# A change to a kernel

A Trainium2 kernel in raw Bass for eight cores. Each change is traced through the code before it is run; then its result is given, and at the end why.

## The reference

~~~python
import jax, jax.numpy as jnp
from jax import lax
import numpy as np
D_MODEL = 1024
BATCH = 4
SEQ = 8192
DEPTH = 1
ATT_HEADS = 8
ATT_KV_HEADS = 2
ATT_HEAD_DIM = 64
WINDOW = 128
ATT_BLOCK = 128
RET_HEADS = 4
RET_QK_DIM = 64
RET_V_DIM = 128
RET_CHUNK = 128
ROT_BASE = 10000.0
ATT_WIDTH = ATT_HEADS * ATT_HEAD_DIM
ATT_KV_WIDTH = ATT_KV_HEADS * ATT_HEAD_DIM
RET_QK_WIDTH = RET_HEADS * RET_QK_DIM
RET_WIDTH = RET_HEADS * RET_V_DIM
MIX_WIDTH = ATT_WIDTH + RET_WIDTH
IN_SPLITS = (ATT_WIDTH, ATT_KV_WIDTH, ATT_KV_WIDTH, ATT_WIDTH,
             RET_QK_WIDTH, RET_QK_WIDTH, RET_WIDTH, RET_WIDTH)
IN_WIDTH = sum(IN_SPLITS)
RMS_EPS = 1e-6
GN_EPS = 1e-6
NEG_INF = -1e30
kernel_name = "hymba_swa_sink_retention_hybrid"
def rmsnorm(x, g):
    xf = x.astype(jnp.float32)
    y = xf * lax.rsqrt(jnp.mean(xf * xf, axis=-1, keepdims=True) + RMS_EPS)
    return (y * g.astype(jnp.float32)).astype(x.dtype)
def sliding_window_attention(q, k, v, sinks):
    B, S = q.shape[0], q.shape[1]
    N = S // ATT_BLOCK
    G = ATT_HEADS // ATT_KV_HEADS
    q = q.reshape(B, N, ATT_BLOCK, ATT_KV_HEADS, G, ATT_HEAD_DIM)
    k = k.reshape(B, N, ATT_BLOCK, ATT_KV_HEADS, ATT_HEAD_DIM)
    v = v.reshape(B, N, ATT_BLOCK, ATT_KV_HEADS, ATT_HEAD_DIM)
    def with_prev(t):
        prev = jnp.concatenate([jnp.zeros_like(t[:, :1]), t[:, :-1]], axis=1)
        return jnp.concatenate([prev, t], axis=2)
    kk, vv = with_prev(k), with_prev(v)
    scale = ATT_HEAD_DIM ** -0.5
    s = jnp.einsum('bnqhgd,bnkhd->bnhgqk', q, kk).astype(jnp.float32) * scale
    qi = jnp.arange(ATT_BLOCK)[:, None]
    kj = jnp.arange(2 * ATT_BLOCK)[None, :]
    diff = qi + ATT_BLOCK - kj
    band = (diff >= 0) & (diff < WINDOW)
    in_cur = kj >= ATT_BLOCK
    blk = jnp.arange(N)[:, None, None]
    valid = band[None] & ((blk > 0) | in_cur[None])
    s = jnp.where(valid[None, :, None, None], s, NEG_INF)
    sink = jnp.broadcast_to(
        sinks.astype(jnp.float32).reshape(ATT_KV_HEADS, G)[None, None, :, :, None, None],
        s.shape[:-1] + (1,))
    p = jax.nn.softmax(jnp.concatenate([s, sink], axis=-1), axis=-1)[..., :-1]
    o = jnp.einsum('bnhgqk,bnkhd->bnqhgd', p.astype(v.dtype), vv)
    return o.reshape(B, S, ATT_WIDTH)
def rotate_pairs(t, cos, sin):
    B, S, H, D = t.shape
    tf = t.astype(jnp.float32).reshape(B, S, H, D // 2, 2)
    a, b = tf[..., 0], tf[..., 1]
    c, s = cos[None, :, None, :], sin[None, :, None, :]
    out = jnp.stack([a * c - b * s, a * s + b * c], axis=-1)
    return out.reshape(B, S, H, D).astype(t.dtype)
def retention(q, k, v, gn_gain):
    B, S = q.shape[0], q.shape[1]
    C = RET_CHUNK
    N = S // C
    pos = jnp.arange(S, dtype=jnp.float32)
    theta = 1.0 / (ROT_BASE ** jnp.linspace(0.0, 1.0, RET_QK_DIM // 2, dtype=jnp.float32))
    ang = pos[:, None] * theta[None, :]
    cos, sin = jnp.cos(ang), jnp.sin(ang)
    q = rotate_pairs(q, cos, sin)
    k = rotate_pairs(k, cos, sin) * (RET_QK_DIM ** -0.5)
    log_gamma = jnp.log(1.0 - 2.0 ** (-5.0 - jnp.arange(RET_HEADS, dtype=jnp.float32)))
    idx = jnp.arange(C, dtype=jnp.float32)
    rel = idx[:, None] - idx[None, :]
    decay_in = jnp.where(rel >= 0, jnp.exp(log_gamma[:, None, None] * jnp.maximum(rel, 0.0)), 0.0)
    k_dec = jnp.exp(log_gamma[:, None] * (C - 1 - idx)[None, :])
    q_dec = jnp.exp(log_gamma[:, None] * (idx + 1)[None, :])
    chunk_decay = jnp.exp(log_gamma * C)
    q = q.reshape(B, N, C, RET_HEADS, RET_QK_DIM)
    k = k.reshape(B, N, C, RET_HEADS, RET_QK_DIM)
    v = v.reshape(B, N, C, RET_HEADS, RET_V_DIM)
    sc = jnp.einsum('bnchd,bnmhd->bnhcm', q, k) * decay_in[None, None]
    o_inner = jnp.einsum('bnhcm,bnmhe->bnche', sc, v)
    kv_chunk = jnp.einsum('bnmhd,bnmhe,hm->bnhde', k, v, k_dec).astype(jnp.float32)
    def step(state, kv):
        return state * chunk_decay[None, :, None, None] + kv, state
    init = jnp.zeros((B, RET_HEADS, RET_QK_DIM, RET_V_DIM), jnp.float32)
    _, prev = lax.scan(step, init, jnp.moveaxis(kv_chunk, 1, 0))
    prev = jnp.moveaxis(prev, 0, 1)
    o_cross = jnp.einsum('bnchd,bnhde,hc->bnche', q, prev, q_dec)
    o = (o_inner + o_cross).astype(jnp.float32).reshape(B, S, RET_HEADS, RET_V_DIM)
    mu = jnp.mean(o, axis=-1, keepdims=True)
    var = jnp.mean(jnp.square(o - mu), axis=-1, keepdims=True)
    o = (o - mu) * lax.rsqrt(var + GN_EPS)
    o = o.reshape(B, S, RET_WIDTH) * gn_gain.astype(jnp.float32)
    return o.astype(v.dtype)
def setup_inputs(seed: int = 0) -> dict:
    key = jax.random.key(seed)
    ks = jax.random.split(key, 8)
    x = jax.random.normal(ks[0], (BATCH, SEQ, D_MODEL), jnp.float32)
    norm_g = 1.0 + 0.02 * jax.random.normal(ks[1], (DEPTH, D_MODEL), jnp.float32)
    w_in = jax.random.normal(ks[2], (DEPTH, D_MODEL, IN_WIDTH), jnp.float32) * D_MODEL ** -0.5
    att_sinks = 0.5 * jax.random.normal(ks[3], (DEPTH, ATT_HEADS), jnp.float32)
    ret_gn_g = 1.0 + 0.02 * jax.random.normal(ks[4], (DEPTH, RET_WIDTH), jnp.float32)
    w_out = jax.random.normal(ks[5], (DEPTH, MIX_WIDTH, D_MODEL), jnp.float32) * MIX_WIDTH ** -0.5
    final_g = 1.0 + 0.02 * jax.random.normal(ks[6], (D_MODEL,), jnp.float32)
    return {"x": x, "norm_g": norm_g, "w_in": w_in, "att_sinks": att_sinks,
            "ret_gn_g": ret_gn_g, "w_out": w_out, "final_g": final_g}
def reference(x, norm_g, w_in, att_sinks, ret_gn_g, w_out, final_g):
    B, S = x.shape[0], x.shape[1]
    cuts = np.cumsum(IN_SPLITS)[:-1].tolist()
    for l in range(DEPTH):
        h = rmsnorm(x, norm_g[l])
        proj = jnp.einsum('bsd,de->bse', h, w_in[l])
        aq, ak, av, az, rq, rk, rv, rz = jnp.split(proj, cuts, axis=-1)
        a = sliding_window_attention(
            aq.reshape(B, S, ATT_HEADS, ATT_HEAD_DIM),
            ak.reshape(B, S, ATT_KV_HEADS, ATT_HEAD_DIM),
            av.reshape(B, S, ATT_KV_HEADS, ATT_HEAD_DIM),
            att_sinks[l]) * jax.nn.silu(az)
        r = retention(
            rq.reshape(B, S, RET_HEADS, RET_QK_DIM),
            rk.reshape(B, S, RET_HEADS, RET_QK_DIM),
            rv.reshape(B, S, RET_HEADS, RET_V_DIM),
            ret_gn_g[l]) * jax.nn.silu(rz)
        mix = jnp.concatenate([a, r], axis=-1)
        x = x + jnp.einsum('bse,ed->bsd', mix, w_out[l])
    return rmsnorm(x, final_g)
~~~

## The kernel

This version passes the check below. Parts that the changes do not touch are left out, as marked.

~~~python
import math
from contextlib import ExitStack
import numpy as np
import ml_dtypes
import concourse.bass as bass
import concourse.mybir as mybir
from concourse.bass_utils import run_bass_kernel_spmd
F32 = mybir.dt.float32
BF16 = mybir.dt.bfloat16
AF = mybir.ActivationFunctionType
ALU = mybir.AluOpType
AX = mybir.AxisListType
D = 1024
NCORES = 8
SEQ = 8192
HALF = SEQ // 2
CH = 128
RMS_EPS = 1e-6
# ... lines 19 to 26 stand in the diff
NX = 7
NTB = 5
# ... lines 29 to 43 stand in the diff
       "pv", "orr", "kv", "o0", "o1", "mt"]
)
class Passed:
    def __init__(self, e):
        self.e = e
        self.level = {}
    def wait_ge(self, sem, n):
        if n > self.level.get(sem.name, 0):
            self.e.wait_ge(sem, n)
            self.level[sem.name] = n
def build_program(NP, NM):
# ... lines 55 to 59 left out
    x_d = dram("x_all", [NT * CH, D], F32)
    cs_d = dram("cs_pre", [128, NP * 64], F32)
# ... lines 62 to 67 left out
    fg_d = dram("fg_rep", [128, D], F32)
    gn_d = dram("gn_col", [128, 4], F32)
    snk_d = dram("sinks_rep", [128, 8], F32)
    msk_d = dram("masks", [128, 512], BF16)
    cz_d = dram("causal01", [128, 512], F32)
    cd_d = dram("cdtab", [128, 256], F32)
    idb_d = dram("ident_bf", [128, 128], BF16)
    out_d = dram("out", [NM * CH, D], F32, kind="ExternalOutput")
    def sb(name, shape, dt):
        return es.enter_context(nc.sbuf_tensor(name, list(shape), dt))
    def slots(name, n, shape, dt):
        return [sb(f"{name}{i}", shape, dt) for i in range(n)]
    Wa = sb("Wa", [128, 8, WA], BF16)
    Wb = sb("Wb", [128, 8, WB], BF16)
# ... lines 82 to 84 left out
    fg_rep = sb("fg_rep_s", [128, D], F32)
    gn_col = sb("gn_col_s", [128, 8], F32)
    sinks = sb("sinks_s", [128, 8], F32)
    negsinkmax = sb("negsinkmax", [128, 1], F32)
    masks = sb("masks_s", [128, 512], BF16)
    causal = sb("causal_s", [128, 512], F32)
    cdtab = sb("cdtab_s", [128, 256], F32)
    ident_bf = sb("ident_bf_s", [128, 128], BF16)
    neghalf = sb("neghalf", [128, 8], F32)
    cst = sb("cst", [128, 8], F32)
    sinkmax = sb("sinkmax", [128, 1], F32)
    ones_bf = sb("ones_bf", [128, 128], BF16)
    sinks2 = sb("sinks2", [128, 8], F32)
    wstage = slots("wstage", NST, [128, WP], F32)
    xs = slots("xs", NX, [128, DE], F32)
    tb_all = sb("tb", [128, NTB * 512], F32)
    tb = [tb_all[:, i * 512:(i + 1) * 512] for i in range(NTB)]
    junk = sb("junk", [128, DE], BF16)
    stat = slots("stat", 4, [128, 4], F32)
    hm = slots("hh", 2, [128, D], BF16)
    hT = slots("hT", 2, [128, D], BF16)
    aqT = slots("aqT", 2, [128, 512], BF16)
    kTa = [[sb(f"kTa{i}_{g}", [128, 128], BF16) for g in range(2)] for i in range(NKV)]
    Vaug = slots("Vaug", NKV, [128, 2, 65], BF16)
    rotu = sb("rotu0", [128, 512], F32)
    rotw = sb("rotw0", [128, 512], F32)
    qkp_all = sb("qkp", [128, 2 * 1024 + 128], BF16)
    qkp = [qkp_all[:, i * 1024:(i + 1) * 1024] for i in range(2)]
    qkT = slots("qkT", 2, [128, 8, 128], BF16)
    rv = slots("rv", 3, [128, 512], BF16)
# ... lines 115 to 120 stand in the diff
    sqk = sb("sqk0", [128, 128], BF16)
    Mq = slots("Mq", 2, [128, 2], F32)
    Mk = slots("Mk", 3, [128, 2], F32)
    tmpc = slots("tmpc", 2, [128, 8], F32)
    negC = slots("negC", 2, [128, 2], F32)
    osq = sb("osq0", [128, 4, 132], F32)
    esk = slots("esk", 2, [128, 8], F32)
    scD = slots("scD", 2, [128, 512], BF16)
    Sst = sb("Sst", [128, 2, 128], F32)
# ... lines 130 to 132 left out
    gg = sb("gg0", [128, 512], F32)
    mix = slots("mix", 2, [128, D], BF16)
    mixT = slots("mixT", 2, [128, D], BF16)
# ... lines 136 to 138 left out
    NHS = len(ring)
    ring = [ring[(i - NP) % NHS] for i in range(NHS)]
    Gbf, GT = yy[0][:, 0:D].bitcast(BF16), yy[1][:, 0:D].bitcast(BF16)
    def hh(c):
        return ring[c % NHS] if c < NP else hm[(c - NP) % 2]
# ... lines 144 to 146 left out
    def ring_bank(j, k):
        return bank[RING[(2 * j + k) % 4]]
# ... lines 149 to 153 left out
    block = es.enter_context(nc.Block())
    def tbx(c):
        return (4, 0, 1, 2, 3)[(c - NP) % NTB]
    def hte_dve(c):
# ... lines 158 to 163 stand in the diff
        w = Passed(e)
# ... lines 165 to 171 stand in the diff
        def load_w(n):
            st, q, _ = w_piece(n)
            if n >= NST:
                free_stage(n - NST)
# ... lines 176 to 182 stand in the diff
                e.dma_start(out=st[:, 0:D], in_=wo_d[kb * 128:(kb + 1) * 128, :]).then_inc(q, 16)
        def free_stage(n):
# ... lines 185 to 194 stand in the diff
                w.wait_ge(s["wo"], n - 18 + 1)
        def load_tb(c):
            if c < NP + NTB:
                if c > NP:
                    w.wait_ge(s["rotw"], NP // 2 - 4 + c - NP)
# ... lines 200 to 236 stand in the diff
            e.dma_start_transpose(out=hT[c % 2][:].rearrange("p (k t) -> p k t", k=8), in_=hh(c)[:]).then_inc(s[f"th{c % 2}"], 16)
        def qk_transposed(m):
            w.wait_ge(s["qkb"], NP // 2 + m + 1)
            if m >= 2:
# ... lines 241 to 248 left out
        def store(m):
            w.wait_ge(s["fin"], m + 1)
            e.dma_start(out=out_d[m * CH:(m + 1) * CH, :], in_=yy[m % 2][:, 0:D]).then_inc(s[f"st{m % 2}"], 16)
        qk_transposed(0)
        rows_transposed(NP + 2)
        for n in range(20, 26):
            load_w(n)
# ... lines 256 to 275 left out
        e.wait_ge(s["st0"], 16 * n0)
        e.wait_ge(s["st1"], 16 * (NM - 1 - n0))
        e.wait_ge(s["sl0"], 16)
        e.wait_ge(s["sl1"], 16)
    def pe_program(e):
        w = Passed(e)
        def rows_of(c):
            if c < NP + NPE:
                w.wait_ge(s["hTe_d"], n_hte(c, True))
                w.wait_ge(s["hTe_a"], n_hte(c, False))
            else:
                w.wait_ge(s[f"th{c % 2}"], 16 * ((c - NP - NPE) // 2 + 1))
        def by_token(out, W, w0, n, c):
            for kb in range(8):
                last = e.matmul(out, lhsT=hT[c % 2][:, kb * 128:(kb + 1) * 128], rhs=W[:, kb, w0:w0 + n],
                                start=(kb == 0), stop=(kb == 7))
            return last
        def by_feature(out, W, w0, c):
            for kb in range(8):
                last = e.matmul(out, lhsT=W[:, kb, w0:w0 + 128], rhs=hT[c % 2][:, kb * 128:(kb + 1) * 128],
# ... lines 296 to 302 stand in the diff
            if c == 0:
                w.wait_ge(s["ident"], 16)
            pb = bank[c % 2].bitcast(BF16)
            for kb in range(8):
                last = e.transpose(pb[:, kb * 128:(kb + 1) * 128], hh(c)[:, kb * 128:(kb + 1) * 128], ident_bf[:])
            last.then_inc(s["tp"], 1)
        def prefix_keys(c):
            b = bank[RING[2 + (c // 2) % 2]]
            rows_of(c)
            if c == 0:
# ... lines 313 to 319 stand in the diff
                for half in range(2):
                    last = e.matmul(bank[3 + j * 2 + half],
                                    lhsT=qk_pre[(c // 2) % 4][:, (c % 2) * 256 + j * 128:(c % 2) * 256 + (j + 1) * 128],
                                    rhs=hh(c)[:, half * 512:(half + 1) * 512], start=(c == 0), stop=(c == NP - 1))
            last.then_inc(s["g"], 1)
        def key_value(c, b, done):
            by_feature(b[:, 0:128], Wa, A_AK, c)
            by_token(b[:, 128:256], Wa, A_AV, 128, c).then_inc(done, 1)
        for i in range(NP + 1):
            if i >= 5:
                prefix_state(i - 5)
# ... lines 331 to 337 stand in the diff
        transposes(NP + 1)
        def project(j):
# ... lines 340 to 351 stand in the diff
                w.wait_ge(s["rotw"], NP // 2)
                e.matmul(bank[7][:, 0:128], lhsT=ones_bf[:], rhs=sqk[:], start=True, stop=True).then_inc(s["nkp"], 1)
                rows_of(NP + 1)
# ... lines 355 to 368 stand in the diff
            elif j <= 3:
                w.wait_ge(s["Mk"], j + 1)
            else:
                w.wait_ge(s["yy1"], j - 3)
            by_token(ring_bank(j, 3), Wa, A_RV, 512, c).then_inc(s["rvp"], 1)
            w.wait_ge(s["sqq"], j + 1)
            e.matmul(ring_bank(j, 4)[:, 0:512], lhsT=ones_bf[:], rhs=sqq[:], start=True, stop=True).then_inc(s["nq"], 1)
# ... lines 376 to 381 stand in the diff
            by_token(ring_bank(j, 6), Wb, B_AZ, 512, c).then_inc(s["az"], 1)
            w.wait_ge(s["rv"], j + 1)
            by_token(ring_bank(j, 7), Wb, B_RZ, 512, c).then_inc(s["rz"], 1)
        def scores(m):
            x, y = pairs(m)
            w.wait_ge(s["aqT"], m + 1)
            for blk, first in ((0, x), (1, y)):
                slot = (NP + m - 1 + blk) % NKV
                if blk == 0:
                    if m == 0:
                        w.wait_ge(s["gte_d"], 1)
# ... lines 393 to 396 left out
                else:
                    w.wait_ge(s["kT"], 2 * (m + 2))
                    if m == 0:
                        w.wait_ge(s["s0"], 2)
# ... lines 401 to 404 left out
                for g in range(2):
# ... lines 406 to 408 left out
                    last = e.matmul(b, lhsT=kTa[slot][g][:], rhs=aqT[m % 2][:], start=not masked, stop=True)
                last.then_inc(s["sc0"] if blk == 0 else s["sc1"], 1)
        def retention_scores(m):
# ... lines 412 to 414 left out
            for j in range(2):
                for r in range(2):
                    q = r * 2 + j
                    last = e.matmul(b[:, q * 128:(q + 1) * 128], lhsT=qkT[m % 2][:, r * 4 + 2 + j, :],
                                    rhs=qkT[m % 2][:, r * 4 + j, :], start=True, stop=True)
            last.then_inc(s["scT"], 1)
        def values(m):
# ... lines 422 to 424 left out
            for g in range(2):
                for j in range(4):
                    for blk in range(2):
                        last = e.matmul(pair[:, g * 512 + j * 65:g * 512 + (j + 1) * 65],
# ... lines 429 to 431 left out
        def retention_out(m):
# ... lines 433 to 435 left out
            for j in range(2):
                for r in range(2):
# ... lines 438 to 441 left out
                    last = e.matmul(o, lhsT=qkT[m % 2][:, r * 4 + j, :], rhs=Sbf[m % 2][:, j, :], start=False, stop=True)
            last.then_inc(s["orr"], 1)
        def state(m):
            b = bank[pairs(m)[0] + 1]
            for j in range(2):
                for r in range(2):
                    q = r * 2 + j
                    last = e.matmul(b[:, j * 128:(j + 1) * 128],
# ... lines 450 to 452 left out
        def output(m):
# ... lines 454 to 458 left out
            for half in range(2):
# ... lines 460 to 468 left out
                for kb in range(8):
                    last = e.matmul(b, lhsT=mixT[m % 2][:, kb * 128:(kb + 1) * 128],
                                    rhs=Wo[:, kb, half * 512:(half + 1) * 512], start=(kb == 0), stop=(kb == 7))
                last.then_inc(s["o0"] if half == 0 else s["o1"], 1)
        def first_state_transposes():
            for j in range(2):
                w.wait_ge(s["gbf_a"], 2)
                w.wait_ge(s["gbf_d"], 2)
                pb = bank[3 + j].bitcast(BF16)
                for kb in range(8):
                    last = e.transpose(pb[:, kb * 128:(kb + 1) * 128],
                                       Gbf[:, j * 1024 + kb * 128:j * 1024 + (kb + 1) * 128], ident_bf[:])
                last.then_inc(s["gt"], 1)
        def first_state():
            for j in range(2):
                w.wait_ge(s["gte_d"] if j == 0 else s["gte_a"], 1)
                for kb in range(8):
                    last = e.matmul(bank[5][:, j * 256:(j + 1) * 256],
                                    lhsT=GT[:, j * 1024 + kb * 128:j * 1024 + (kb + 1) * 128],
                                    rhs=Wa[:, kb, A_RV:A_RV + 512].rearrange("p (r j e) -> p j r e", r=2, j=2)[:, j],
                                    start=(kb == 0), stop=(kb == 7))
            last.then_inc(s["gf"], 1)
# ... lines 491 to 496 stand in the diff
            if t == 0:
                project(1)
                first_state()
# ... lines 500 to 518 left out
        for kb in range(8):
            last = e.transpose(pb[:, kb * 128:(kb + 1) * 128], mix[m % 2][:, kb * 128:(kb + 1) * 128], ident_bf[:])
        last.then_inc(s["mt"], 1)
        output(NM - 1)
# ... lines 523 to 542 stand in the diff
                w.wait_ge(s[f"th{c % 2}"], 16 * ((c - 2 - NP - NPE) // 2 + 1))
            e.activation(out=hh(c)[:], in_=xs[c % NX][:, 0:D], func=AF.Copy, scale=stat[c % 4][:, 2:3]).then_inc(s["hh_a"], 1)
        def evict_rows(c):
            w.wait_ge(s["tp"], c + 1)
            if c >= 2:
                w.wait_ge(s["kp"], c - 1)
            e.activation(out=hT[c % 2][:], in_=bank[c % 2].bitcast(BF16)[:, 0:1024], func=AF.Copy).then_inc(s["hTe_a"], 1)
        def cast_keys(n):
            st, q, v = w_piece(n)
            w.wait_ge(q, v)
# ... lines 553 to 570 stand in the diff
            if kb < 4:
                e.activation(out=Wo[:, kb, :], in_=st[:, 0:D], func=AF.Copy).then_inc(s["wo"], 1)
            else:
                w.wait_ge(s["gnc"], 1)
                e.activation(out=Wo[:, kb, :], in_=st[:, 0:D], func=AF.Copy, scale=gn_col[:, kb:kb + 1]).then_inc(s["wo"], 1)
        def evict_queries(j):
            b = ring_bank(j, 0)
            w.wait_ge(s["aq"], j + 1)
            e.activation(out=aqT[j % 2][:], in_=b, func=AF.Copy).then_inc(s["aqT"], 1)
            e.activation(out=sqq[:], in_=b, func=AF.Square).then_inc(s["sqq"], 1)
        def evict_values(c, b):
            w.wait_ge(s["kT"], 2 * (c - NP + 2))
            e.activation(out=Vaug[c % NKV][:, :, 0:64], in_=b[:, 128:256].rearrange("p (g d) -> p g d", g=2),
                         func=AF.Copy).then_inc(s["va"], 1)
            e.activation(out=sqk[:], in_=b[:, 0:128], func=AF.Square).then_inc(s["sqk"], 1)
        def evict_rv(j):
            w.wait_ge(s["rvp"], j + 1)
            e.activation(out=rv[j % 3][:], in_=ring_bank(j, 3), func=AF.Copy).then_inc(s["rv"], 1)
        def gates(j):
            for gi in range(2):
                w.wait_ge(s["az"] if gi == 0 else s["rz"], j + 1)
                e.activation(out=gate[j % 2][:, gi * 512:(gi + 1) * 512], in_=ring_bank(j, 6 + gi), func=AF.Tanh,
                             scale=0.5).then_inc(s["tanh"], 1)
        def exponentials(m, blk):
            w.wait_ge(s["sc0"] if blk == 0 else s["sc1"], m + 1)
            w.wait_ge(s["negC"], m + 1)
            e.activation(out=PT[m % 2][blk][:], in_=two(pairs(m)[blk]), func=AF.Exp, bias=negC[m % 2][:, 0:1],
                         scale=ATT_SCALE).then_inc(s["exp0"] if blk == 0 else s["exp1"], 1)
        def sink(m):
            if m == 0:
                w.wait_ge(s["sk1"], 1)
            e.activation(out=esk[m % 2][:], in_=sinks2[:], func=AF.Exp, bias=negC[m % 2][:, 0:1], scale=1.0).then_inc(s["esk"], 1)
# ... lines 603 to 608 left out
        def state(m):
            if m == 0:
                w.wait_ge(s["s0"], 2)
            else:
                w.wait_ge(s["sst"], 2 * m)
            e.activation(out=Sbf[m % 2][:], in_=Sst[:], func=AF.Copy).then_inc(s["sbf"], 1)
        def square_y(m):
            w.wait_ge(s["yy1"], m + 1)
            if m >= 1:
                w.wait_ge(s["sqy"], m)
            w.wait_ge(s["sqx"], min(NT, NP + m + 6) if m < NM - 6 else NT)
            e.activation(out=junk[:, 0:D + 1], in_=yy[m % 2][:, 0:D + 1], func=AF.Square,
# ... lines 621 to 628 stand in the diff
            if not hte_dve(i):
# ... lines 630 to 637 stand in the diff
        rows(NP + NPE)
# ... lines 639 to 644 stand in the diff
            e.activation(out=Gbf[:, 2 * i * 512:(2 * i + 1) * 512], in_=bank[3 + 2 * i], func=AF.Copy).then_inc(s["gbf_a"], 1)
        gates(0)
        cast_out(0)
        evict_queries(1)
        w.wait_ge(s["gt"], 2)
        e.activation(out=GT[:, 1024:2048], in_=bank[4].bitcast(BF16)[:, 0:1024], func=AF.Copy).then_inc(s["gte_a"], 1)
        w.wait_ge(s["akav"], 2)
        evict_values(NP + 1, ring_bank(1, 1))
        for kb in range(1, 4):
            cast_out(kb)
        for t in range(NM):
# ... lines 656 to 669 left out
            if c < NT:
                rows(c)
# ... lines 672 to 681 left out
            elif t == 2:
                w.wait_ge(s["late5"], 16)
                e.activation(out=fg_rep[:], in_=fg_rep[:], func=AF.Copy, scale=math.sqrt(D)).then_inc(s["fgs"], 1)
        for m in range(NM - 3, NM):
            square_y(m)
# ... lines 687 to 697 stand in the diff
                w.wait_ge(s["kp"], c - 1)
            if c == NP + 1:
# ... lines 700 to 706 stand in the diff
            if kb >= 1:
                w.wait_ge(s["wv"], kb)
            e.tensor_reduce(out=vmean[:], in_=v, axis=AX.X, op=ALU.add).then_inc(s["rvsum"], 1)
            w.wait_ge(s["gs"], 1)
            w.wait_ge(s["rvsum"], kb + 1)
            e.tensor_scalar(out=vmean[:], in0=vmean[:], scalar1=col, scalar2=1.0 / 128, op0=ALU.mult,
                            op1=ALU.mult).then_inc(s["rvmean"], 1)
            w.wait_ge(s["rvmean"], kb + 1)
            e.scalar_tensor_tensor(out=Wa[:, kb, 0:512].rearrange("p (h e) -> p h e", h=4), in0=v, scalar=col,
                                   in1=vmean[:].unsqueeze(2).to_broadcast([128, 4, 128]), op0=ALU.mult,
                                   op1=ALU.subtract).then_inc(s["wv"], 1)
        def rotation(n, b, t3, u4, w4, outs, split):
# ... lines 719 to 721 left out
            w.wait_ge(s["qkb"], n)
            e.tensor_tensor(out=u4, in0=src, in1=cC.unsqueeze(2).to_broadcast([128, 8, 2, 32]), op=ALU.mult).then_inc(s["rotu"], 1)
            e.tensor_tensor(out=w4, in0=src, in1=cS.unsqueeze(2).to_broadcast([128, 8, 2, 32]), op=ALU.mult).then_inc(s["rotw"], 1)
            w.wait_ge(s["rotw"], n + 1)
            e.tensor_tensor(out=outs[0], in0=split(u4[:, :, 0, :]), in1=split(w4[:, :, 1, :]), op=ALU.subtract).then_inc(s["qka"], 1)
            e.tensor_tensor(out=outs[1], in0=split(w4[:, :, 0, :]), in1=split(u4[:, :, 1, :]), op=ALU.add).then_inc(s["qkb"], 1)
# ... lines 728 to 743 left out
                e.tensor_copy(out=kTa[c % NKV][g][g * 64:(g + 1) * 64, :], in_=b[g * 64:(g + 1) * 64, 0:128]).then_inc(s["kT"], 1)
# ... lines 745 to 748 left out
            e.tensor_reduce(out=Mq[j % 2][:, 0:1], in_=ring_bank(j, 4)[:, 0:512], axis=AX.X, op=ALU.max).then_inc(s["Mq"], 1)
# ... lines 750 to 825 left out
        def retention_mix(m):
            w.wait_ge(s["gpow"], m + 1)
            w.wait_ge(s["gg"], m + 1)
            e.tensor_tensor(out=mix[m % 2][:, 512:1024].rearrange("p (h e) -> p h e", h=4),
                            in0=gg[:].rearrange("p (h e) -> p h e", h=4),
                            in1=gns[m % 2][:, 8:12].unsqueeze(2).to_broadcast([128, 4, 128]), op=ALU.mult).then_inc(s["mixr"], 1)
        def residual(m):
            for half in range(2):
                w.wait_ge(s["o0"] if half == 0 else s["o1"], m + 1)
                if m >= 2:
                    w.wait_ge(s[f"st{m % 2}"], 16 * (m // 2))
                e.tensor_tensor(out=yy[m % 2][:, half * 512:(half + 1) * 512], in0=ring_bank(m + 3, 8 + half),
                                in1=xs[(NP + m) % NX][:, half * 512:(half + 1) * 512], op=ALU.add).then_inc(
                                    s["yy0"] if half == 0 else s["yy1"], 1)
        def finish(m):
            w.wait_ge(s["ypow"], m + 1)
            if m == 0:
                w.wait_ge(s["fgs"], 1)
            y = yy[m % 2]
            for a, z in ((0, D),) if m < NM - 1 else ((0, 512), (512, D)):
                e.scalar_tensor_tensor(out=y[:, a:z], in0=y[:, a:z], scalar=stat2[m % 2][:, 2:3], in1=fg_rep[:, a:z],
# ... lines 847 to 863 stand in the diff
        w.wait_ge(s["late0"], 16)
        e.tensor_scalar(out=gn_col[:, 4:8], in0=gn_col[:, 0:4], scalar1=0.5 * math.sqrt(128.0), scalar2=None,
                        op0=ALU.mult).then_inc(s["gnc"], 1)
        w.wait_ge(s["late1"], 16)
        e.tensor_scalar(out=sinks2[:], in0=sinks[:], scalar1=math.log(2.0), scalar2=None, op0=ALU.add).then_inc(s["sk1"], 1)
        e.tensor_reduce(out=sinkmax[:], in_=sinks[:], axis=AX.X, op=ALU.max).then_inc(s["sk2"], 1)
        w.wait_ge(s["sk2"], 1)
        e.tensor_scalar(out=negsinkmax[:], in0=sinkmax[:], scalar1=-1.0, scalar2=None, op0=ALU.mult).then_inc(s["sk3"], 1)
# ... lines 872 to 874 left out
        evict_keys(NP, ring_bank(0, 1))
        rotate_main(0)
        for i in range(2):
            w.wait_ge(s["g"], NP)
            e.tensor_copy(out=Gbf[:, (2 * i + 1) * 512:(2 * i + 2) * 512], in_=bank[4 + 2 * i]).then_inc(s["gbf_d"], 1)
# ... lines 880 to 887 left out
        e.tensor_copy(out=GT[:, 0:1024], in_=bank[3].bitcast(BF16)[:, 0:1024]).then_inc(s["gte_d"], 1)
# ... lines 889 to 938 left out
    def pool_program(e):
        w = Passed(e)
        e.memset(neghalf[:], -0.5)
        for x in xs[:-1]:
            e.memset(x[:, D:D + 1], math.sqrt(D * RMS_EPS))
        e.memset(xs[-1][:, D:D + 1], math.sqrt(D * RMS_EPS)).then_inc(s["ebias"], 1)
# ... lines 945 to 948 left out
                e.memset(kTa[i][g][:], 0.0)
            e.memset(Vaug[i][:], 2.0)
        for y in yy:
# ... lines 952 to 976 stand in the diff
            w.wait_ge(s["exp0"] if blk == 0 else s["exp1"], m + 1)
            sgn, op = (1, ALU.is_gt) if blk == 0 else (-1, ALU.is_ge)
            p = PT[m % 2][blk][:]
            e.affine_select(out=p, in_=p, pattern=[[0, 8], [-sgn, 128]], compare_op=op, fill=0.0, base=0,
                            channel_multiplier=sgn).then_inc(s["sel"], 1)
        def group_scale(m):
# ... lines 983 to 986 left out
            e.tensor_tensor(out=G[:, 8:12], in0=G[:, 0:4], in1=neghalf[:, 0:4], op=ALU.pow).then_inc(s["gpow"], 1)
        def out_scale(m):
            w.wait_ge(s["sqy"], m + 1)
            if m >= 2:
# ... lines 991 to 1008 stand in the diff
            band(t, 1)
            if t >= 3:
                out_scale(t - 3)
            if NP + t + 3 < NT:
                row_scale(NP + t + 3)
# ... lines 1014 to 1031 left out
def _prefix_tables(pos0_list):
# ... lines 1033 to 1035 left out
    cs = np.zeros((128, n_all, 2, 32), np.float32)
    dk = np.zeros((128, n_all, 4), np.float32)
# ... lines 1038 to 1043 left out
def _const_tables(pos0_list):
# ... lines 1045 to 1048 left out
    dk = gam[None, :] ** (127.0 - i[:, None]) / 8.0
# ... lines 1050 to 1059 left out
def _static_consts():
# ... lines 1061 to 1064 left out
    t4 = lambda a: np.tile(a, (1, 4))
    gam = 1.0 - 2.0 ** (-5.0 - np.arange(4, dtype=np.float64))
    cd = gam ** 128.0
    causal = np.concatenate([np.where(j <= i, 1.0 / cd[2 * jj + r], 0.0) for r in range(2) for jj in range(2)],
                            1).astype(np.float32)
    cdtab = np.zeros((128, 2, 128), np.float32)
    for r in range(2):
        for jj in range(2):
            cdtab[r * 64:(r + 1) * 64, jj] = cd[2 * jj + r]
    return dict(mp0=t4(mp0), mp=t4(mp), causal=causal, cdtab=cdtab.reshape(128, 256),
                ident=np.eye(128, dtype=np.float32))
def _prep_weights(w_in, w_out):
    w = np.asarray(w_in, np.float32)[0]
    cuts = np.cumsum([512, 128, 128, 512, 256, 256, 512, 512])[:-1]
    aq, ak, av, az, rq, rk, rv, rz = np.split(w, cuts, axis=1)
    p = _perm_ret_qk()
    rq, rk = rq[:, p], rk[:, p]
    ho = _head_order()
    rv, rz = rv[:, ho], rz[:, ho]
# ... lines 1084 to 1090 stand in the diff
def _core_inputs(xb, first_half, NP, NM, pos_main0, shared):
    main = xb[pos_main0:pos_main0 + NM * CH]
    if first_half:
        pre = np.zeros((NP * CH, D), np.float32)
# ... lines 1095 to 1100 left out
    masks = sc["mp0"] if first_half else sc["mp"]
    d = dict(shared["common"])
    d["x_all"] = np.ascontiguousarray(np.concatenate([pre, main], 0), dtype=np.float32)
    d["cs_pre"], d["dk_pre"] = _prefix_tables(pos0[:NP])
    d["tabs"] = _const_tables(pos0[NP:])
    d["masks"] = masks.astype(ml_dtypes.bfloat16)
    return d
def _shared(norm_g, w_in, att_sinks, ret_gn_g, w_out, final_g):
    sc = _static_consts()
    wk, wr, wo = _prep_weights(w_in, w_out)
# ... lines 1111 to 1119 left out
    NP = NM = HALF // CH
# ... lines 1121 to 1133 left out
~~~

## The check

Each version is built for the chip and then run in the instruction-level simulator with its race detector on. The run must end, and the outputs must be finite and agree with the reference within bounds. A version can fail by a data race, a semaphore race, a deadlock, NaN or inf, wrong values, a read of memory that it has not written, or a refusal by the build. The simulator fills memory that was never written with NaN and refuses most reads of bytes that still belong to an earlier tile.

## Change 1, to the kernel above

~~~diff
--- before.py
+++ after.py
@@ -19,8 +19,8 @@
 GN_EPS = 1e-6
 NEG = -30000.0
 ATT_SCALE = 64 ** -0.5
-A_RV, A_AK, A_AV, A_RQ, A_RK = 0, 512, 640, 768, 1024
-B_AQ, B_AZ, B_RZ = 0, 512, 1024
+A_RV, A_AK, A_AV, A_AQ = 0, 512, 640, 768
+B_AZ, B_RZ, B_RQ, B_RK = 0, 512, 1024, 1280
 WA = 1280
 WB = 1536
 WP = 1280
@@ -29,15 +29,16 @@
 NST = 3
 NKV = 4
 NPE = 2
+NHD = 3
 DE = D + 8
 SEMS = (
     [f"xl{i}" for i in range(NX)] + [f"tl{i}" for i in range(NTB)] + [f"ws{i}" for i in range(NST)]
-    + ["th0", "th1", "tq0", "tq1", "tm0", "tm1", "st0", "st1", "sl0", "sl1", "ident", "gcol", "cs0", "cs1", "dkt",
+    + ["th0", "th1", "tq0", "tq1", "tm0", "tm1", "st0", "st1", "sl0", "sl1", "ident", "gcol", "cs0", "cs1", "cs2", "cs3", "dkt",
        "late0", "late1", "late2", "late3", "late4", "late5"]
-    + ["setup", "ebias", "gen", "rstd", "sel", "gpow", "ypow"]
+    + ["setup", "ebias", "hh_p", "gen", "rstd", "sel", "gpow", "ypow"]
     + ["sqx", "hh_a", "hTe_a", "wk", "wb", "wa", "wo", "gbf_a", "gte_a", "fgs", "aqT", "sqq", "va", "sqk", "rv", "tanh", "esk",
        "exp0", "exp1", "osq", "sbf", "sqy"]
-    + ["gs", "hh_d", "hTe_d", "rvsum", "rvmean", "wv", "rotu", "rotw", "qka", "qkb", "gbf_d", "gte_d", "s0", "gnc", "sk1", "sk2", "sk3",
+    + ["gs", "hh_d", "rr", "one", "dkr", "hTe_d", "rvsum", "rvmean", "wv", "rotu", "rotw", "qka", "qkb", "gbf_d", "gte_d", "s0", "gnc", "sk1", "sk2", "sk3",
        "kT", "Mq", "scD", "gaz", "grz", "Mk", "t1", "t2", "negC", "den", "rec", "ga", "mixa", "gg", "sst", "gns",
        "mixr", "mixTe", "yy0", "yy1", "fin"]
     + ["tp", "kp", "akav_p", "g", "gt", "gf", "aq", "nkp", "akav", "rqrk", "rvp", "nq", "scT", "az", "rz", "nk", "sc0", "sc1",
@@ -115,6 +116,9 @@
     gate_all = sb("gate", [128, 2048], F32)
     gate = [gate_all[:, i * 1024:(i + 1) * 1024] for i in range(2)]
     dkt = sb("dkt", [128, NP * 4], F32)
+    dkr = sb("dkr", [128, 4 * 8], F32)
+    ssq = sb("ssq", [128, 8], F32)
+    rr = sb("rr", [128, 8], F32)
     PT = [[sb(f"PT{i}_{u}", [128, 1024], BF16) for u in range(2)] for i in range(2)]
     qk_pre = [PT[1][i // 2][:, (i % 2) * 512:(i % 2 + 1) * 512] for i in range(4)]
     sqq = sb("sqq0", [128, 512], BF16)
@@ -158,6 +162,12 @@
         return c % 3 != 2
     def n_hte(c, dve):
         return sum(1 for i in range(c + 1) if hte_dve(i) == dve)
+    def piece_after(c):
+        return 2 + (c - 5) // 5 * 2 + (c % 5 == 3) if c >= 5 and c % 5 in (1, 3) else None
+    def wait_rows(w, c):
+        w.wait_ge(s["hh_d"], min(c + 1, NHD) + max(0, c + 2 - NP))
+        if c >= NHD:
+            w.wait_ge(s["hh_p"], min(c + 1, NP - 1) - NHD)
     def w_piece(n):
         return wstage[n % NST], s[f"ws{n % NST}"], 16 * (n // NST + 1)
     def sp_program(e):
@@ -165,7 +175,8 @@
         def load_x(c):
             if c >= NX:
                 if c - NX < NP:
-                    w.wait_ge(s["hh_d"], c - NX + 1)
+                    wait_rows(w, c - NX)
+                    w.wait_ge(s["sqx"], c - NX + 1)
                 else:
                     w.wait_ge(s["yy1"], c - NX - NP + 1)
             e.dma_start(out=xs[c % NX][:, 0:D], in_=x_d[c * CH:(c + 1) * CH, :]).then_inc(s[f"xl{c % NX}"], 16)
@@ -176,7 +187,7 @@
             if n < 2:
                 e.dma_start(out=st[:, 0:1024], in_=wk_d[:, n * 1024:(n + 1) * 1024]).then_inc(q, 16)
             elif n < 18:
-                kb, part = (n - 2) // 2, (n - 2) % 2
+                kb, part = (n - 2) % 8, (n - 2) // 8
                 e.dma_start(out=st[:, :], in_=wr_d[kb * 128:(kb + 1) * 128, part * WP:(part + 1) * WP]).then_inc(q, 16)
             else:
                 kb = n - 18
@@ -185,10 +196,10 @@
             if n < 2:
                 w.wait_ge(s["wk"], 4 * (n + 1))
             elif n < 18:
-                kb, part = (n - 2) // 2, (n - 2) % 2
+                kb, part = (n - 2) % 8, (n - 2) // 8
                 if part == 0:
                     w.wait_ge(s["wv"], kb + 1)
-                    w.wait_ge(s["wa"], 2 * (kb + 1))
+                    w.wait_ge(s["wa"], kb + 1)
                 else:
                     w.wait_ge(s["wb"], kb + 1)
             else:
@@ -200,37 +211,35 @@
             else:
                 w.wait_ge(s["rotw"], NP // 2 + c - NTB - NP + 1)
             e.dma_start(out=tb[tbx(c)], in_=tab_d[(c - NP) * CH:(c - NP + 1) * CH, :]).then_inc(s[f"tl{tbx(c)}"], 16)
+        def load_cs(i):
+            e.dma_start(out=gate_all[:, i * 512:(i + 1) * 512], in_=cs_d[:, i * 512:(i + 1) * 512]).then_inc(s[f"cs{i}"], 16)
+        load_x(0)
         e.dma_start(out=ident_bf[:, :], in_=idb_d[:, :]).then_inc(s["ident"], 16)
         e.dma_start(out=g_col[:, :], in_=g_d[:, :]).then_inc(s["gcol"], 16)
         load_w(0)
         load_w(1)
-        load_x(0)
         load_x(1)
-        e.dma_start(out=gate_all[:, 0:1024], in_=cs_d[:, 0:1024]).then_inc(s["cs0"], 16)
         e.dma_start(out=dkt[:, :], in_=dk_d[:, :]).then_inc(s["dkt"], 16)
-        for c in range(2, 5):
+        load_cs(0)
+        for c in range(2, NP + NPE):
             load_x(c)
-        load_w(2)
-        nw = 3
-        for c in range(5, NP + NPE):
-            load_x(c)
-            if c % 2 == 0 and nw < 18:
-                load_w(nw)
-                nw += 1
-            if c == 12:
-                e.dma_start(out=gate_all[:, 1024:2048], in_=cs_d[:, 1024:2048]).then_inc(s["cs1"], 16)
-            if c == 28:
-                for i, (t, d) in enumerate(((gn_col[:, 0:4], gn_d), (sinks, snk_d), (cdtab, cd_d), (masks, msk_d),
-                                            (causal, cz_d), (fg_rep, fg_d))):
-                    e.dma_start(out=t[:, :], in_=d[:, :]).then_inc(s[f"late{i}"], 16)
-        while nw < 20:
-            load_w(nw)
-            nw += 1
+            if piece_after(c) is not None:
+                load_w(piece_after(c))
+            if c in (7, 14, 21):
+                load_cs(c // 7)
+        for n in range(14, 18):
+            load_w(n)
         load_tb(NP)
+        for i, (t, d) in enumerate(((gn_col[:, 0:4], gn_d), (sinks, snk_d), (cdtab, cd_d), (masks, msk_d),
+                                    (causal, cz_d))):
+            e.dma_start(out=t[:, :], in_=d[:, :]).then_inc(s[f"late{i}"], 16)
         load_x(NP + 2)
         load_tb(NP + 1)
         load_x(NP + 3)
         load_tb(NP + 2)
+        load_w(18)
+        load_w(19)
+        e.dma_start(out=fg_rep[:, :], in_=fg_d[:, :]).then_inc(s["late5"], 16)
         def rows_transposed(c):
             w.wait_ge(s["hh_a"], c - NP - NPE + 1)
             w.wait_ge(s["rz"], c - 2 - NP + 1)
@@ -296,7 +305,7 @@
                                 start=(kb == 0), stop=(kb == 7))
             return last
         def transposes(c):
-            w.wait_ge(s["hh_d"], c + 1)
+            wait_rows(w, c)
             if c >= 2:
                 w.wait_ge(s["hTe_d"], n_hte(c - 2, True))
                 w.wait_ge(s["hTe_a"], n_hte(c - 2, False))
@@ -313,7 +322,7 @@
                 w.wait_ge(s["wk"], 8)
             if c % 2 == 0 and c >= 4:
                 w.wait_ge(s["rotw"], c // 2 - 1)
-            by_token(b[:, (c % 2) * 256:(c % 2 + 1) * 256], Wa, A_RK, 256, c).then_inc(s["kp"], 1)
+            by_token(b[:, (c % 2) * 256:(c % 2 + 1) * 256], Wb, B_RK, 256, c).then_inc(s["kp"], 1)
         def prefix_state(c):
             w.wait_ge(s["qkb"], c // 2 + 1)
             for j in range(2):
@@ -331,7 +340,7 @@
             transposes(i)
             if i >= 1:
                 prefix_keys(i - 1)
-        w.wait_ge(s["wa"], 16)
+        w.wait_ge(s["wa"], 8)
         w.wait_ge(s["rotw"], NP // 2 - 1)
         key_value(NP - 1, bank[2], s["akav_p"])
         prefix_state(NP - 4)
@@ -340,12 +349,10 @@
             c = NP + j
             b = ring_bank(j, 0)
             rows_of(c)
-            if j == 0:
-                w.wait_ge(s["wb"], 8)
-            else:
+            if j >= 1:
                 w.wait_ge(s["gaz"], j)
             for q in range(4):
-                last = by_feature(b[:, q * 128:(q + 1) * 128], Wb, B_AQ + q * 128, c)
+                last = by_feature(b[:, q * 128:(q + 1) * 128], Wa, A_AQ + q * 128, c)
             last.then_inc(s["aq"], 1)
             if j == 0:
                 w.wait_ge(s["sqk"], 1)
@@ -355,14 +362,8 @@
             else:
                 w.wait_ge(s["grz"], j)
             key_value(c, ring_bank(j, 1), s["akav"])
-            if j == 0:
-                w.wait_ge(s["kT"], 2)
-                w.wait_ge(s["va"], 1)
-            elif j <= 3:
-                w.wait_ge(s["Mq"], j)
-            else:
-                w.wait_ge(s["yy0"], j - 3)
-            by_token(ring_bank(j, 2), Wa, A_RQ, 512, c).then_inc(s["rqrk"], 1)
+            if j > 0:
+                queries_keys(j)
             if j == 0:
                 w.wait_ge(s["Mk"], 1)
                 w.wait_ge(s["wv"], 8)
@@ -376,6 +377,16 @@
             w.wait_ge(s["kT"], 2 * (j + 2))
             w.wait_ge(s["sqk"], j + 2)
             e.matmul(ring_bank(j, 5)[:, 0:128], lhsT=ones_bf[:], rhs=sqk[:], start=True, stop=True).then_inc(s["nk"], 1)
+        def queries_keys(j):
+            if j == 0:
+                w.wait_ge(s["kT"], 2)
+                w.wait_ge(s["va"], 1)
+                w.wait_ge(s["wb"], 8)
+            elif j <= 3:
+                w.wait_ge(s["Mq"], j)
+            else:
+                w.wait_ge(s["yy0"], j - 3)
+            by_token(ring_bank(j, 2), Wb, B_RQ, 512, NP + j).then_inc(s["rqrk"], 1)
         def gates(j):
             c = NP + j
             w.wait_ge(s["rotw"], NP // 2 + j + 1)
@@ -491,6 +502,7 @@
         project(0)
         for c in range(NP - 3, NP):
             prefix_state(c)
+        queries_keys(0)
         gates(0)
         first_state_transposes()
         for t in range(NM):
@@ -523,20 +535,24 @@
     def act_program(e):
         w = Passed(e)
         def square_x(c):
-            sx, st = c % NX, c % 4
+            sx = c % NX
             w.wait_ge(s[f"xl{sx}"], 16 * (c // NX + 1))
             if c == 0:
                 w.wait_ge(s["ebias"], 1)
-            if c >= 4:
-                w.wait_ge(s["rstd"], c - 3)
+            if 8 <= c < NP + 7:
+                w.wait_ge(s["rr"], (c - 8) // 2 + 1)
+            elif c == NP + 7:
+                w.wait_ge(s["rstd"], 1)
+            elif c >= NP + 8:
+                w.wait_ge(s["rstd"], c - 6 - NP)
             if c >= 1:
                 w.wait_ge(s["sqx"], c)
             if c >= NP + 6:
                 w.wait_ge(s["sqy"], c - NP - 5)
             e.activation(out=junk[:, 0:D + 1], in_=xs[sx][:, 0:D + 1], func=AF.Square,
-                         accum_out=stat[st][:, 0:1]).then_inc(s["sqx"], 1)
+                         accum_out=ssq[:, c % 8:c % 8 + 1]).then_inc(s["sqx"], 1)
         def rows(c):
-            w.wait_ge(s["rstd"], c + 1)
+            w.wait_ge(s["rstd"], c + 2 - NP)
             if c < NP + NPE + 2:
                 w.wait_ge(s["tp"], c - 1)
             else:
@@ -553,18 +569,17 @@
             w.wait_ge(s["gs"], 1)
             for i in range(4):
                 kb = n * 4 + i
-                e.activation(out=Wa[:, kb, A_RK:WA], in_=st[:, i * 256:(i + 1) * 256], func=AF.Copy,
+                e.activation(out=Wb[:, kb, B_RK:WB], in_=st[:, i * 256:(i + 1) * 256], func=AF.Copy,
                              scale=g_col[:, kb:kb + 1]).then_inc(s["wk"], 1)
         def cast_rest(n):
             st, q, v = w_piece(n)
-            kb, part = (n - 2) // 2, (n - 2) % 2
+            kb, part = (n - 2) % 8, (n - 2) // 8
             col = g_col[:, kb:kb + 1]
             w.wait_ge(q, v)
-            if part == 1:
-                e.activation(out=Wb[:, kb, 256:WB], in_=st[:, :], func=AF.Copy, scale=col).then_inc(s["wb"], 1)
-            else:
-                e.activation(out=Wa[:, kb, 512:1024], in_=st[:, 512:1024], func=AF.Copy, scale=col).then_inc(s["wa"], 1)
-                e.activation(out=Wb[:, kb, 0:256], in_=st[:, 1024:1280], func=AF.Copy, scale=col).then_inc(s["wa"], 1)
+            if part == 0:
+                e.activation(out=Wa[:, kb, A_AK:WA], in_=st[:, A_AK:WA], func=AF.Copy, scale=col).then_inc(s["wa"], 1)
+            else:
+                e.activation(out=Wb[:, kb, 0:B_RK], in_=st[:, :], func=AF.Copy, scale=col).then_inc(s["wb"], 1)
         def cast_out(kb):
             st, q, v = w_piece(18 + kb)
             w.wait_ge(q, v)
@@ -621,8 +636,8 @@
                          accum_out=stat2[m % 2][:, 0:1]).then_inc(s["sqy"], 1)
         square_x(0)
         cast_keys(0)
+        cast_keys(1)
         square_x(1)
-        cast_keys(1)
         square_x(2)
         square_x(3)
         for i in range(NP + NPE):
@@ -630,8 +645,10 @@
                 evict_rows(i)
             if i + 4 < NP + NPE:
                 square_x(i + 4)
-            if i % 2 == 0 and 2 <= i <= 32:
-                cast_rest(2 + (i - 2) // 2)
+                if piece_after(i + 4) is not None:
+                    cast_rest(piece_after(i + 4))
+        for n in range(14, 16):
+            cast_rest(n)
         w.wait_ge(s["akav_p"], 1)
         evict_values(NP - 1, bank[2])
         square_x(NP + NPE)
@@ -639,6 +656,8 @@
         evict_queries(0)
         w.wait_ge(s["akav"], 1)
         evict_values(NP, ring_bank(0, 1))
+        for n in range(16, 18):
+            cast_rest(n)
         evict_rv(0)
         for i in range(2):
             w.wait_ge(s["g"], NP)
@@ -687,11 +706,34 @@
     def dve_program(e):
         w = Passed(e)
         def rows(c):
-            w.wait_ge(s["rstd"], c + 1)
-            if c >= NHS:
+            if c >= NP - 1:
+                w.wait_ge(s["rstd"], c + 2 - NP)
                 w.wait_ge(s["g"], c - NHS + 1)
-            e.tensor_scalar(out=hh(c)[:], in0=xs[c % NX][:, 0:D], scalar1=stat[c % 4][:, 2:3], scalar2=None,
-                            op0=ALU.mult).then_inc(s["hh_d"], 1)
+                e.tensor_scalar(out=hh(c)[:], in0=xs[c % NX][:, 0:D], scalar1=stat[c % 4][:, 2:3], scalar2=None,
+                                op0=ALU.mult).then_inc(s["hh_d"], 1)
+            else:
+                w.wait_ge(s[f"xl{c % NX}"], 16 * (c // NX + 1))
+                e.tensor_copy(out=hh(c)[:], in_=xs[c % NX][:, 0:D]).then_inc(s["hh_d"], 1)
+        def norm_squared(p):
+            q, n = 2 * p % 8, 2
+            if p >= 4:
+                w.wait_ge(s["dkr"], p - 3)
+            if p == NP // 2 - 1:
+                e.memset(rr[:, q + 1:q + 2], 1.0).then_inc(s["one"], 1)
+                n = 1
+            w.wait_ge(s["sqx"], 2 * p + n)
+            e.reciprocal(out=rr[:, q:q + n], in_=ssq[:, q:q + n]).then_inc(s["rr"], 1)
+        def key_scale(p):
+            w.wait_ge(s["rr"], p + 1)
+            if p == NP // 2 - 1:
+                w.wait_ge(s["one"], 1)
+            w.wait_ge(s["dkt"], 16)
+            if p >= 4:
+                w.wait_ge(s["gen"], 2 * (p - 3))
+            q = 2 * p % 8
+            e.tensor_tensor(out=dkr[:, q * 4:q * 4 + 8].rearrange("p (c h) -> p c h", c=2),
+                            in0=dkt[:, p * 8:p * 8 + 8].rearrange("p (c h) -> p c h", c=2),
+                            in1=rr[:, q:q + 2].unsqueeze(2).to_broadcast([128, 2, 4]), op=ALU.mult).then_inc(s["dkr"], 1)
         def evict_rows(c):
             w.wait_ge(s["tp"], c + 1)
             if c >= 2:
@@ -700,7 +742,7 @@
                 w.wait_ge(s["akav_p"], 1)
             e.tensor_copy(out=hT[c % 2][:], in_=bank[c % 2].bitcast(BF16)[:, 0:1024]).then_inc(s["hTe_d"], 1)
         def centred_values(kb):
-            st, q, n = w_piece(2 + 2 * kb)
+            st, q, n = w_piece(2 + kb)
             col = g_col[:, kb:kb + 1]
             v = st[:, 0:512].rearrange("p (h e) -> p h e", h=4)
             w.wait_ge(q, n)
@@ -847,17 +889,24 @@
                                        op0=ALU.mult, op1=ALU.mult).then_inc(s["fin"], 1)
         w.wait_ge(s["gcol"], 16)
         e.tensor_scalar(out=g_col[:, :], in0=g_col[:, :], scalar1=math.sqrt(D), scalar2=None, op0=ALU.mult).then_inc(s["gs"], 1)
-        rows(0)
-        rows(1)
+        for c in range(NHD):
+            rows(c)
+        norm_squared(0)
+        key_scale(0)
         for i in range(NP + NPE):
-            if i + 2 < NP + NPE:
+            if NP - 1 <= i + 2 < NP + NPE:
                 rows(i + 2)
+            if i % 2 == 0 and i + 3 < NP:
+                norm_squared(i // 2 + 1)
             if hte_dve(i):
                 evict_rows(i)
+            if i % 2 == 0 and i + 3 < NP:
+                key_scale(i // 2 + 1)
+            n = piece_after(i + 2)
+            if n is not None and n < 10:
+                centred_values(n - 2)
             if i >= 2 and i % 2 == 0:
                 rotate_prefix((i - 2) // 2)
-            if i % 4 == 2 and i <= 30:
-                centred_values((i - 2) // 4)
         w.wait_ge(s["akav_p"], 1)
         w.wait_ge(s["setup"], 1)
         evict_keys(NP - 1, bank[2])
@@ -952,25 +1001,29 @@
             e.memset(y[:, D:D + 1], math.sqrt(D * RMS_EPS))
         e.memset(osq[:, :, 128:129], 128 * GN_EPS)
         e.memset(qkp_all[:], 0.0).then_inc(s["setup"], 1)
+        def rows(c):
+            w.wait_ge(s[f"xl{c % NX}"], 16 * (c // NX + 1))
+            if c >= NHS:
+                w.wait_ge(s["g"], c - NHS + 1)
+            e.tensor_copy(out=hh(c)[:], in_=xs[c % NX][:, 0:D]).then_inc(s["hh_p"], 1)
         def row_scale(c):
             w.wait_ge(s["sqx"], c + 1)
-            if c >= 4:
-                if c - 4 < NP + NPE:
-                    w.wait_ge(s["hh_d"], c - 3)
-                else:
-                    w.wait_ge(s["hh_a"], c - 3 - NP - NPE)
+            if NP - 1 <= c - 4 < NP + NPE:
+                wait_rows(w, c - 4)
+            elif c - 4 >= NP + NPE:
+                w.wait_ge(s["hh_a"], c - 3 - NP - NPE)
             st = stat[c % 4]
-            e.tensor_tensor(out=st[:, 2:3], in0=st[:, 0:1], in1=neghalf[:, 0:1], op=ALU.pow).then_inc(s["rstd"], 1)
+            e.tensor_tensor(out=st[:, 2:3], in0=ssq[:, c % 8:c % 8 + 1], in1=neghalf[:, 0:1], op=ALU.pow).then_inc(s["rstd"], 1)
         def prefix_table(p):
             c = 2 * p
-            w.wait_ge(s["cs0"] if c < 16 else s["cs1"], 16)
-            w.wait_ge(s["dkt"], 16)
+            w.wait_ge(s[f"cs{c // 8}"], 16)
+            w.wait_ge(s["dkr"], p + 1)
             if p >= 4:
                 w.wait_ge(s["rotw"], p - 3)
             for k in range(2):
                 o = tb[p % 4][:, k * 256:(k + 1) * 256].rearrange("p (c h i) -> p c h i", c=2, h=4)
                 cs = gate_all[:, c * 64:(c + 2) * 64].rearrange("p (c k i) -> p k c i", c=2, k=2)[:, k]
-                dk = dkt[:, c * 4:(c + 2) * 4].rearrange("p (c h) -> p c h", c=2)
+                dk = dkr[:, c % 8 * 4:c % 8 * 4 + 8].rearrange("p (c h) -> p c h", c=2)
                 e.tensor_tensor(out=o, in0=cs.unsqueeze(2).to_broadcast([128, 2, 4, 32]),
                                 in1=dk.unsqueeze(3).to_broadcast([128, 2, 4, 32]), op=ALU.mult).then_inc(s["gen"], 1)
         def band(m, blk):
@@ -991,18 +1044,17 @@
                 w.wait_ge(s["fin"], m - 1)
             st = stat2[m % 2]
             e.tensor_tensor(out=st[:, 2:3], in0=st[:, 0:1], in1=neghalf[:, 0:1], op=ALU.pow).then_inc(s["ypow"], 1)
-        w.wait_ge(s["ebias"], 1)
-        row_scale(0)
-        row_scale(1)
+        for c in range(NHD, 5):
+            rows(c)
         prefix_table(0)
-        row_scale(2)
-        row_scale(3)
-        prefix_table(1)
-        for i in range(NP + NPE):
-            if i + 4 <= NP + NPE:
-                row_scale(i + 4)
-            if i % 2 == 0 and i // 2 + 2 < NP // 2:
-                prefix_table(i // 2 + 2)
+        for i in range(NP):
+            if i + 5 < NP - 1:
+                rows(i + 5)
+            if i % 2 == 0 and i + 2 < NP:
+                prefix_table(i // 2 + 1)
+            if i >= NP - 3:
+                row_scale(i + 2)
+        row_scale(NP + 2)
         for t in range(NM):
             if t > 0:
                 band(t, 0)
@@ -1084,7 +1136,7 @@
     aqp = np.concatenate([np.concatenate([aq[:, j * 64:(j + 1) * 64], aq[:, (j + 4) * 64:(j + 5) * 64]], 1)
                           for j in range(4)], 1)
     wk = np.ascontiguousarray(rk.reshape(8, 128, 256).transpose(1, 0, 2)).reshape(128, 2048)
-    wr = np.ascontiguousarray(np.concatenate([rv, ak, av, rq, aqp, az, rz], 1))
+    wr = np.ascontiguousarray(np.concatenate([rv, ak, av, aqp, az, rz, rq], 1))
     wo = np.asarray(w_out, np.float32)[0]
     wo = np.ascontiguousarray(np.concatenate([wo[:512], wo[512:][ho]], 0))
     return wk, wr, wo
~~~

### Trace

1. Hunks in diff order.
- Constants: aq moves to `Wa` 768:1280; rq and rk move to `Wb` 1024:1536.
- Semaphores: adds `cs2`, `cs3`, `hh_p`, `rr`, `one`, `dkr`; adds `NHD = 3`.
- Buffers: `dkr` [128,32], `ssq` [128,8], `rr` [128,8], all F32.
- Helpers: `piece_after`, `wait_rows`.
- SP: x reload waits, weight piece order, stage release counts, cs quarters, late constants.
- PE: `transposes` waits, `prefix_keys` from `Wb`, `wa` 8, `queries_keys` split off and moved for j=0.
- ACT: `square_x` into `ssq`, `rows` count, casts re-split and re-timed.
- DVE: `rows` only for c<3 and c≥31; `norm_squared`, `key_scale`; `centred_values` re-timed.
- Pool: `rows` for c=3..30; `row_scale` only from 31; `prefix_table` reads `dkr`.
- Host: column order of `wr`.

2. Does the algebra hold? NP=NM=32. Before, `hh` was x·ssq^-0.5. For c≤30 it is now raw x, so the key and the value side each lack ssq^-0.5. The table multiplies `dkt` by `rr` = 1/ssq, which restores both factors in G. Chunk 31 also feeds attention through `key_value(NP - 1)`; it keeps the normalised form, and `e.memset(rr[:, q + 1:q + 2], 1.0)` with p=15, q=6 gives column 7 the value 1. A zero prefix has ssq = D·RMS_EPS, about 1e-3, so `rr` is finite and multiplies zero. Values agree up to rounding.

3. Weight layout. `wr` is rv 512, ak 128, av 128, aqp 512 (1280), then az 512, rz 512, rq 256 (1280). Part 0 writes `Wa[:, kb, 512:1280]` from the same columns, and DVE writes 0:512. Part 1 writes `Wb` 0:1280, and `cast_keys` writes 1280:1536. `by_token(..., Wb, B_RQ, 512, ...)` reads 1024:1536, rq then rk. Consistent.

4. Row counts. DVE increments `hh_d` for c=0,1,2,31,32,33, six in all; Pool increments `hh_p` for 3..30, 28 in all. `wait_rows`: c=0 asks hh_d 1; c=3 asks 3 and hh_p 1; c=30 asks 3 and 28; c=31 asks 4 and 28; c=33 asks 6 and 28. Each matches the producing row.

5. Can an x slot be reloaded early? `load_x(7)` waits hh_d 1 and sqx 1; `load_x(38)` waits hh_d 4 and sqx 32. Both readers are now covered, which matters since the copy no longer implies the square has run. The same waits hold back the next `xl` increment until the Pool, DVE and ACT waiters have passed, so no stale-count race on `xl`.

6. `ssq` reuse. `square_x(8)` asks rr 1, so `norm_squared(0)` has read columns 0 and 1. c=38 asks rr 16, covering c=30 in column 6. c=39 asks rstd 1, which is `row_scale(31)` reading column 7. c=40 asks rstd 2, `row_scale(32)`. Every overwrite follows its reader.

7. `rr` and `dkr` reuse. `norm_squared(4)` waits dkr 1, after `key_scale(0)` read those columns. `key_scale` waits rr p+1 and, at p=15, `one` 1, so the same-queue read after write has explicit waits. `key_scale(4)` waits gen 2, two increments of `prefix_table(0)`. `prefix_table(p)` waits dkr p+1 and reads `dkr` at c%8·4, the columns just written. At p=15 that is 24:32, within 32. Clear.

8. Does removing Pool's `ebias` wait expose `neghalf`? The first `row_scale` is c=31 and waits sqx 32; `square_x(0)` on ACT waits `ebias`, incremented after the `neghalf` memset on Pool. The order reaches Pool through ACT.

9. `rstd` and `stat`. Increments run 31,32,33 (loop i=29..31), 34, then 35 on. DVE `rows(31)` asks 1, ACT `rows(34)` asks 4. Stat slots 3,0,1,2 are fresh for 31..34; `row_scale(35)` waits `wait_rows(31)`, hh_d 4.

10. Weight staging. `piece_after` gives c=6→2, 8→3, 11→4, 13→5, 16→6, 18→7, 21→8, 23→9, 26→10, 28→11, 31→12, 33→13; 14..17 follow. `load_w(5)` frees piece 2: wv 1, wa 1. `load_w(10)` frees 7: wv 6, wa 6. `load_w(13)` frees 10: wb 1. DVE consumes n=2..9 at i=4..21, ACT at i=2..29, in load order. Stage release matches both readers.

11. Could the startup loop deadlock? Pool `rows(i+5)` waits g i+6-NHS; PE runs `prefix_state(i-5)` before `transposes(i)`, needing `rotate_prefix` at DVE iteration at most i-3. That needs `prefix_table(p)`, at Pool iteration 2p-2, and `key_scale(p)`, at DVE iteration 2p-2, whose sqx count 2p+2 comes from ACT iteration 2p-3. Middle trip p=8: Pool i=14 after `rows(19)`, DVE i=14, ACT i=13. All precede `rotate_prefix(8)` at DVE i=18. NHS itself is in omitted lines; the slot waits keep their formula, and five or more slots are assumed. No cycle appears.

12. The boundary. `load_w(17)` needs wb 5, `cast_rest(14)`, issued before ACT waits `akav_p`. `load_x(34)` follows, then `square_x(34)`, `row_scale(34)`, ACT `rows(34)`. `load_w(19)` needs wb 7, `cast_rest(16)`, after `evict_values(NP)`, which needs kT 4 from DVE; DVE waits late0 and late1, issued earlier by SP. `queries_keys(0)` waits wb 8 after the last `prefix_state`. DVE runs `evict_keys(NP)` before `rotate_main(0)`, so project(0) can reach its end without rqrk. Lines 872-874 are left out. No ring closes in the printed lines.

13. Is the delayed `queries_keys(0)` safe on its bank and its hT? It writes `ring_bank(0,2)` after kT 2, va 1 and the earlier sqk 1. Project(0) uses ring positions 0, 1, 3 between, and `gates(0)` reuses position 2 only after rotw 17. `hT[0]` is next overwritten by `rows_transposed(34)`, which waits rz 1, issued in `gates(0)` later on PE.

14. Ring slots now have two writers. Pool waits g for the slot's last PE use; PE had waited `hh_d` or `hh_p`, so DVE-to-Pool and Pool-to-DVE overwrites are ordered through PE. Pool's copy touches SBUF only, as the Trainium skill's GPSIMD reference requires in denying that engine PSUM.

15. cs quarters: `load_cs(1)` follows `load_x(7)`, used by `prefix_table(4)` at Pool i=6; cs3 follows `load_x(21)`, used at i=22. New sizes are 192 bytes per partition. Six more semaphores leave the list below the 256 on the core, of which some are reserved.

16. Nothing printed leads to a failure. The riskiest new access is ACT overwriting `ssq` columns under DVE and Pool readers; the `rr`/`rstd` waits in `square_x` close it. The remaining risk is in the omitted lines around the boundary, and the forecast is a pass.

Verdict before the run: it passes the check (chance of passing: 85 in 100).

### Result

The version passed the check.

## Why change 1 passed

A near version produced NaN or inf:

~~~text
NonfiniteError: den0 has 65536 nonfinite elements, 100%
~~~

From that version to this one (the hunks that bear on the fault; 5 others are left out):

~~~diff
--- before.py
+++ after.py
@@ -705,6 +707,6 @@
         w = Passed(e)
         def rows(c):
-            if c >= NP:
-                w.wait_ge(s["rstd"], c + 1 - NP)
+            if c >= NP - 1:
+                w.wait_ge(s["rstd"], c + 2 - NP)
                 w.wait_ge(s["g"], c - NHS + 1)
                 e.tensor_scalar(out=hh(c)[:], in0=xs[c % NX][:, 0:D], scalar1=stat[c % 4][:, 2:3], scalar2=None,
@@ -714,11 +716,16 @@
                 e.tensor_copy(out=hh(c)[:], in_=xs[c % NX][:, 0:D]).then_inc(s["hh_d"], 1)
         def norm_squared(p):
-            w.wait_ge(s["sqx"], 2 * p + 2)
+            q, n = 2 * p % 8, 2
             if p >= 4:
                 w.wait_ge(s["dkr"], p - 3)
-            q = 2 * p % 8
-            e.reciprocal(out=rr[:, q:q + 2], in_=ssq[:, q:q + 2]).then_inc(s["rr"], 1)
+            if p == NP // 2 - 1:
+                e.memset(rr[:, q + 1:q + 2], 1.0).then_inc(s["one"], 1)
+                n = 1
+            w.wait_ge(s["sqx"], 2 * p + n)
+            e.reciprocal(out=rr[:, q:q + n], in_=ssq[:, q:q + n]).then_inc(s["rr"], 1)
         def key_scale(p):
             w.wait_ge(s["rr"], p + 1)
+            if p == NP // 2 - 1:
+                w.wait_ge(s["one"], 1)
             w.wait_ge(s["dkt"], 16)
             if p >= 4:
@@ -888,5 +895,5 @@
         key_scale(0)
         for i in range(NP + NPE):
-            if NP <= i + 2 < NP + NPE:
+            if NP - 1 <= i + 2 < NP + NPE:
                 rows(i + 2)
             if i % 2 == 0 and i + 3 < NP:
@@ -1042,9 +1049,9 @@
         prefix_table(0)
         for i in range(NP):
-            if i + 5 < NP:
+            if i + 5 < NP - 1:
                 rows(i + 5)
             if i % 2 == 0 and i + 2 < NP:
                 prefix_table(i // 2 + 1)
-            if i >= NP - 2:
+            if i >= NP - 3:
                 row_scale(i + 2)
         row_scale(NP + 2)
~~~

The place most easily broken is chunk 31, the last prefix chunk. The change feeds raw x to the projections and puts the missing 1/ssq into the prefix key table. That repairs only the summed state G, where key and value each lack one ssq^-0.5. Chunk 31 is also read by `key_value(NP - 1, bank[2], s["akav_p"])`, whose attention keys and values never meet that table.

The line that keeps it right is `if c >= NP - 1:` in DVE `rows`, which scales chunk 31 by `stat[c % 4][:, 2:3]`. Pool copies only up to chunk 30 (`if i + 5 < NP - 1:`), and `e.memset(rr[:, q + 1:q + 2], 1.0)` stops a second scaling in G.

The near version had `if c >= NP:` and copied chunk 31 raw. Since `g_col` carries `math.sqrt(D)`, 32, and the normalised row carries ssq^-0.5, about 1/32 for unit-variance x, its keys and values came out about 32 times too large. The message names `den0`, 100% nonfinite. Likely the key-norm bound in `negC` grew with them, every exponential underflowed, and a zero denominator was inverted; the lines forming `negC` and den are left out, so that chain is inferred. The rule comes from the code: a reader outside the compensated product needs the normalised row.

The trace in hindsight. The forecast was right. Step 2 decided it: chunk 31 "also feeds attention" and "keeps the normalised form", with column 7 of `rr` set to 1; steps 4, 6 and 9 recount the matching 6, 28, 16 and `rstd` values correctly. Step 16 names `ssq` reuse as the riskiest access, while the near run failed on the chunk that step 2 closed. Step 11 assumed "five or more slots" because NHS is not printed, step 12 rested on unprinted lines at the boundary, and step 13 on `RING`, also unprinted. The pass settles those doubts for the simulator: no deadlock and no reported race. It settles nothing about a chip, which was not run.

To carry over. When a normalisation factor is moved out of a row and into a later table, list every reader of that row and check that each gets the factor exactly once, boundary chunks shared with another branch above all.
